# A change to a kernel

A Trainium2 kernel in Tile for eight cores. Each change is traced through the code before it is run; then its result is given, and at the end why.

## The inputs

From the reference program:

~~~python
D_MODEL = 1024
BATCH = 1
SEQ = 256
DEPTH = 1
DEC_BATCH = 1
DEC_SEQ = 1024
PAST_LEN = 128
HEAD_DIM = 64
A_HEADS = 8
A_KV_HEADS = 2
A_WINDOW = 128
B_GROUPS = ((128, 1), (512, 4), (2048, 16))
B_HEADS_PER_GROUP = 4
B_HEADS = B_HEADS_PER_GROUP * len(B_GROUPS)
N_BIAS_HEADS = A_HEADS + B_HEADS
REL_BUCKETS = 32
REL_MAX_DISTANCE = 1024
D_FF = 4 * D_MODEL
A_Q = A_HEADS * HEAD_DIM
A_KV = A_KV_HEADS * HEAD_DIM
B_W = B_HEADS * HEAD_DIM
B_OUT = B_HEADS_PER_GROUP * HEAD_DIM
IN_COLS = A_Q + 2 * A_KV + 3 * B_W + 2 * D_MODEL
RMS_EPS = 1e-6
NEG_INF = -1e30
kernel_name = 'hybrid_gated_window_dilated_encoder'
_drawn_inputs = setup_float32
def setup_float32(seed: int = 0) -> dict:
    key = jax.random.key(0)
    ks = jax.random.split(key, 14)
    def nrm(k, shape, scale):
        return scale * jax.random.normal(k, shape, jnp.float32)
    return {
        'x_prompt': nrm(ks[0], (BATCH, SEQ, D_MODEL), 1.0),
        'x_sample': nrm(ks[1], (DEC_BATCH, DEC_SEQ, D_MODEL), 1.0),
        'rel_bias': nrm(ks[2], (REL_BUCKETS, N_BIAS_HEADS), 0.5),
        'g_mix': 1.0 + nrm(ks[3], (DEPTH, D_MODEL), 0.05),
        'w_in': nrm(ks[4], (DEPTH, D_MODEL, IN_COLS), D_MODEL ** -0.5),
        'b_gate': nrm(ks[5], (DEPTH, 2 * D_MODEL), 0.1),
        'w_branch_a': nrm(ks[6], (DEPTH, A_Q, D_MODEL), A_Q ** -0.5),
        'w_branch_b': nrm(ks[7], (DEPTH, B_OUT, D_MODEL), B_OUT ** -0.5),
        'w_out': nrm(ks[8], (DEPTH, D_MODEL, D_MODEL), D_MODEL ** -0.5),
        'attn_sink': nrm(ks[9], (DEPTH, A_HEADS), 0.5),
        'g_mlp': 1.0 + nrm(ks[10], (DEPTH, D_MODEL), 0.05),
        'w_up': nrm(ks[11], (DEPTH, D_MODEL, D_FF), D_MODEL ** -0.5),
        'w_down': nrm(ks[12], (DEPTH, D_FF, D_MODEL), D_FF ** -0.5),
        'g_final': 1.0 + nrm(ks[13], (D_MODEL,), 0.05),
    }
def setup_float32(seed=0):
    import zlib
    import numpy as np
    out = dict(_drawn_inputs(seed))
    spreads = {}
    factors = {'g_mix': 6.058, 'b_gate': 8.0, 'attn_sink': 8.0, 'g_mlp': 4.64}
    for name, (base, spread) in spreads.items():
        noise = np.random.default_rng([zlib.crc32(name.encode()), seed]).standard_normal(out[name].shape)
        drawn = base * np.exp(spread * noise) if base else spread * noise
        out[name] = __import__('jax').numpy.asarray(drawn.astype(out[name].dtype))
    for name, factor in factors.items():
        out[name] = (out[name] * factor).astype(out[name].dtype)
    return out
def setup_inputs():
    return {k: jnp.asarray(v).astype(jnp.bfloat16) for k, v in setup_float32(0).items()}
~~~

## The kernel

This version passes the check below. Parts that the changes do not touch are left out, as marked.

~~~python
import numpy as np
import ml_dtypes
from concourse import mybir
import concourse.bass as bass
from concourse.masks import make_identity
from concourse.replica_groups import get_cc_xor_peer_info
BF = mybir.dt.bfloat16
F16 = mybir.dt.float16
F32 = mybir.dt.float32
ACT = mybir.ActivationFunctionType
ALU = mybir.AluOpType
GROUPS = [list(range(8))]
D = 1024
W = 512
# ... lines 15 to 25 left out
def _lines():
    d = np.arange(W) - C
    out = np.zeros((33, 9, W), np.float32)
    def put(i, steps, valid, scale):
        b = _bucket(steps * scale)
# ... lines 31 to 46 left out
def kernel(tc, ins, outs):
    nc = tc.nc
    xs_d, xp_d = ins["x_sample"][0], ins["x_prompt"][0]
    w_in, w_a, w_b, w_o = ins["w_in"][0], ins["w_branch_a"][0], ins["w_branch_b"][0], ins["w_out"][0]
# ... lines 51 to 56 left out
    lines_d = nc.dram_tensor("bias_lines", [8, W], BF)
    pid = nc.sync.partition_id()
    pa = nc.scalar.partition_id()
    as_, aj_ = pa % 2, pa // 2
    pg = nc.gpsimd.partition_id()
    from contextlib import ExitStack
    with ExitStack() as st, nc.allow_non_contiguous_dma(reason="small vectors"):
        cst = st.enter_context(tc.sbuf_pool(name="cst", bufs=1))
        wk = st.enter_context(tc.sbuf_pool(name="wk", bufs=1))
        rg = st.enter_context(tc.sbuf_pool(name="rg", bufs=1))
        ps = st.enter_context(tc.psum_pool(name="ps", bufs=1))
        L0 = 81920
        def pmm(*a, **k):
            return tc.keep_in_program_order(nc.tensor.matmul(*a, **k))
# ... lines 71 to 77 stand in the diff
            return ps.tile([128, 512], F32, name="pmm", tag="mm", bufs=2)
        def p_s():
            return ps.tile([128, 512], F32, name="pss", tag="s", bufs=2)
        xo1 = cst.tile([128, D], BF, name="xo1")
        xo2 = cst.tile([32, D], BF, name="xo2")
        nc.sync.dma_start(out=xo1[:], in_=xs_d[bass.ds(pid * 128, 128), :])
        nc.sync.dma_start(out=xo2[:], in_=xp_d[bass.ds(pid * 32, 32), :])
        tab = cst.tile([33, 4], BF, name="tab")
        nc.vector.memset(tab[:], 1.0)
        oneh = rg.tile([33, 8 * W], BF, name="oneh", offset=L0 + 40960)
        snk_b = cst.tile([128, 1], BF, name="snk_b")
        vec = cst.tile([8, 128], BF, name="vec")
        vec2 = cst.tile([24, 128], BF, name="vec2")
        vdma = nc.gpsimd.dma_start(out=vec[0:8, :], in_=ins["g_mix"][0].rearrange("(a b) -> a b", b=128))
        ident = cst.tile([128, 128], BF, name="ident")
        make_identity(nc, ident[:])
        for out, in_ in ((tab[0:32, 0:1], ins["rel_bias"][:, bass.ds(pa, 1)]),
                         (tab[0:32, 1:4], ins["rel_bias"][:, bass.ds(aj_ + 8, 3, step=4)]),
                         (oneh[:, 0:2 * W], onehot_d[:, bass.ds((1 - as_) * W, 2 * W)])):
            tc.keep_in_program_order(nc.scalar.dma_start(out=out, in_=in_))
        warm = cst.tile([128, 1], F32, name="warm")
        nc.vector.memset(warm[:], 0.0)
        tc.keep_in_program_order(nc.scalar.activation(warm[:], warm[:], ACT.Square))
        tc.keep_in_program_order(nc.sync.dma_start(out=oneh[:, 2 * W:8 * W], in_=onehot_d[:, 3 * W:9 * W]))
        ident16 = cst.tile([128, 128], F16, name="ident16")
        nc.vector.tensor_copy(ident16[:], ident[:])
        ident2 = cst.tile([128, 128], BF, name="ident2")
        nc.vector.tensor_scalar_mul(ident2[:], ident[:], 2.0)
        mhalf = cst.tile([128, 1], F32, name="mhalf")
        nc.vector.memset(mhalf[:], -0.5)
        zer = cst.tile([128, 512], BF, name="zer")
        nc.vector.memset(zer[:], 0.0)
        slots = list(range(10)) + list(range(10)) + list(range(10, 17)) + [0, 1, 2]
        nxt = [0]
        def wchunk():
            n = nxt[0]
            nxt[0] += 1
            return rg.tile([128, 4096], BF, name=f"ch{n}", offset=8192 * slots[n])
        def load(out, in_, after=()):
            d = nc.sync.dma_start(out=out, in_=in_)
            tc.keep_in_program_order(d)
            hold_for(d, after)
            return d
        def hold_for(d, after):
            for e in after:
# ... lines 123 to 133 stand in the diff
            t = wchunk()[:].rearrange("p (k f) -> p k f", k=8)
# ... lines 135 to 142 stand in the diff
            pmm(pz[:, :], lhsT=zer[:, 0:128], rhs=zer[:], start=True, stop=True)
        pvv = p_tr()
        ptp(pvv[:, 0:8], vec[:], ident[0:8, 0:8])
        gT = cst.tile([128, 8], BF, name="gT")
        nc.vector.tensor_copy(gT[:], pvv[:, 0:8])
        LN = []
        lines = rg.tile([128, 2, W], BF, name="lines", offset=L0 + 53248)
        for t in range(2):
            pl = p_s()
            for c in range(4):
                i = 4 * t + c
                pmm(pl[32 * c:32 * c + 32, :], lhsT=tab[:, LINE_COL[i]:LINE_COL[i] + 1].to_broadcast([33, 32]), rhs=oneh[:, i * W:(i + 1) * W], start=True, stop=True, tile_position=(0, 32 * c))
            LN.append((lines[:, t, :], pl))
        for x, p, c0 in ((xo1, 128, 0), (xo2, 32, 128)):
            junk = wk.tile([128, D], BF, name="junk", tag="junk", bufs=1)
            ss = wk.tile([128, 2], F32, name="ss", tag="ss", bufs=2)
            rs = wk.tile([128, 1], F32, name="rs", tag="rs", bufs=2)
            if p == 128:
                nc.vector.tensor_tensor_reduce(out=junk[0:p, 0:480], in0=x[:, 0:480], in1=x[:, 0:480], scale=1.0, scalar=0.0, op0=ALU.mult, op1=ALU.add, accum_out=ss[0:p, 0:1])
                gp(nc.scalar.activation(junk[0:p, 480:D], x[:, 480:D], ACT.Square, accum_out=ss[0:p, 1:2]))
                gp(nc.gpsimd.tensor_scalar(rs[0:p], ss[0:p, 0:1], ss[0:p, 1:2], EPS * D, op0=ALU.add, op1=ALU.add))
            else:
                gp(nc.scalar.activation(junk[0:p], x[:], ACT.Square, accum_out=ss[0:p, 0:1]))
                gp(nc.gpsimd.tensor_scalar(rs[0:p], ss[0:p, 0:1], EPS * D, None, op0=ALU.add))
            gp(nc.gpsimd.tensor_tensor(out=rs[0:p], in0=rs[0:p], in1=mhalf[0:p], op=ALU.pow))
            xh = rg.tile([128, D], F16, name="xh", tag="xh", bufs=2, offset=L0 + 49152)
            nc.vector.tensor_scalar(xh[0:p], x[:], rs[0:p], 32.0, op0=ALU.mult, op1=ALU.mult)
            if p == 32:
                pz = p_mm()
                for _ in range(4):
                    pmm(pz[:, :], lhsT=zer[:, 0:128], rhs=zer[:], start=True, stop=True)
            for h in range(2):
                pt = p_tr(F16)
                for k in range(4):
                    kk = 4 * h + k
# ... lines 178 to 186 stand in the diff
        def skew(li, f0, nf):
            return bass.AP(tensor=lines_d, offset=li * W + C + f0 - 127, ap=[[1, 128], [1, nf]])
        flip = cst.tile([128, 128], BF, name="flip")
        nc.gpsimd.memset(flip[:], 0.0)
        nc.gpsimd.affine_select(out=flip[:], in_=flip[:], compare_op=ALU.not_equal, fill=1.0, base=-127, pattern=[[1, 128]], channel_multiplier=1)
        snd1 = rg.tile([128, 8, 480], F16, name="snd1", offset=L0)
        send = cst.tile([128, 8, 160], BF, name="send")
        gp(nc.gpsimd.memset(snd1[64:128, :, 80:160], 0.0))
        gp(nc.gpsimd.memset(send[64:128, :, 80:160], 0.0))
        gq = nc.gpsimd
        TR = rg.tile([128, 1664], BF, name="TR", offset=L0 + 36864)
        TT = cst.tile([128, 1664], BF, name="TT")
        def multi(li, f0, nl, nf):
# ... lines 200 to 212 stand in the diff
        r1 = rg.tile([128, 8, 480], F16, name="r1", offset=L0 + 11520)
        r2 = rg.tile([128, 8, 240], F16, name="r2", offset=L0 + 19200)
        def rd(h, out, in_):
            if h == 0:
                return nc.scalar.copy(out, in_)
            return nc.vector.tensor_copy(out, in_)
        def qkv(pc):
            for _ in qkv_steps(pc):
                pass
            return qdone[pc]
        qdone = {}
        def qkv_steps(pc):
            last = qdone[pc] = []
            pq = p_s() if pc < 8 and pc % 2 else p_mm()
            for m in range(2):
                if m:
# ... lines 229 to 280 stand in the diff
        QC = rg.tile([128, 768], F16, name="QC", offset=L0 + 23040)
        QK23 = rg.tile([128, 3, 640], F16, name="QK23", offset=L0 + 24576)
# ... lines 283 to 300 stand in the diff
                nc.vector.tensor_copy(QK23[:, c, 0:512].rearrange("p (r f) -> p r f", r=8), v[:, c, :, 0:64])
            for c in range(3):
                nc.vector.tensor_copy(QK23[:, c, 512:640].rearrange("p (r f) -> p r f", r=8), v[:, c, :, 64:80])
            pt = p_tr(F16)
            for a in range(5):
                src = QK23[:, 2, a:512:4] if a < 4 else QK23[:, 2, 512:640]
                ptp(pt[:, 128 * a:128 * a + 128], src, ident16[:])
            nc.scalar.copy(V23[:], pt[:, 0:640].rearrange("p (a f) -> p a f", a=5))
        evac_ctr = [0]
        def evac(dst, src):
            evac_ctr[0] += 1
            if evac_ctr[0] % 3 == 0:
                nc.vector.tensor_copy(dst, src)
            else:
                nc.scalar.copy(dst, src)
        def p_transpose(P, nk, dg):
            pt = p_tr(F32)
            for i in range(nk):
                pmm(pt[:, 128 * i:128 * i + 128], lhsT=P[:, 128 * i:128 * i + 128], rhs=dg[:], start=True, stop=True)
            PT = rg.tile([128, 4, 128], BF, name="PT", tag="PT", bufs=4, offset=L0 + 32768)
            evac(PT[:, 0:nk, :], pt[:, 0:128 * nk].rearrange("p (n f) -> p n f", n=nk))
            return PT
        def diag(col):
# ... lines 324 to 329 stand in the diff
        def a_geom(b):
            prompt = b >= 8
            q0, nblk = (b - 8, 2) if prompt else (b, 8)
            lo, hi = max(q0 - 1, 0), min(q0 + 1, nblk - 1)
            nk = hi - lo + 1
            n = 128 * nk
            return prompt, q0, lo, hi, nk, n, 128 * (lo - (q0 - 1))
        def a_s(b):
            prompt, q0, lo, hi, nk, n, f0 = a_geom(b)
            sp = p_s()
            if prompt:
# ... lines 341 to 355 stand in the diff
            stT[b] = p_transpose(P, nk, dg)
        def a_v(b):
            prompt, q0, lo, hi, nk, n, f0 = a_geom(b)
            PT = stT.pop(b)
            o = oB if b // 4 != 1 else oA
            c = 128 * (b % 4)
            for i in range(nk):
                pmm(o[0:64, c:c + 128], lhsT=VV[:, (8 if prompt else 0) + lo + i, 0:64], rhs=PT[:, i, :], start=(i == 0), stop=(i == nk - 1))
            if b == 3 or b == 7:
                nc.vector.tensor_copy(send[0:64, b - 3:b + 1, 0:128], o[0:64, :].rearrange("p (c f) -> p c f", c=4))
        mB = cst.tile([128, 8], F32, name="mB")
        mR0 = cst.tile([128, 4], F32, name="mR0")
        stt = cst.tile([128, 8, 2], BF, name="stt")
        denB = cst.tile([128, 8], F32, name="denB")
        P1 = rg.tile([128, 4, 512], BF, name="P1", offset=L0 + 46080)
        PR = rg.tile([128, 4, 384], BF, name="PR", offset=L0 + 50176)
        def b1_geom(b):
            lo = max(128 * b - 64, 0)
            hi = min(128 * b + 192, 512)
            return lo, hi - lo, lo - (128 * b - 64)
        def s_b1(b):
            lo, n, f0 = b1_geom(b)
            sp = p_s()
# ... lines 379 to 401 stand in the diff
        def joint1():
            nc.vector.tensor_copy(stt[:, :, 1], denB[:])
            q1, q2 = p_s(), p_s()
            for b in range(4):
                pmm(q1[0:2, 128 * b:128 * b + 128], lhsT=stt[:, b, :], rhs=ident[:], start=True, stop=True)
            for a in range(4):
                pmm(q2[0:2, a:512:4], lhsT=stt[:, 4 + a, :], rhs=ident[:], start=True, stop=True)
            t1 = wk.tile([2, 512], BF, name="mrow", tag="mrow")
            nc.scalar.copy(t1[:], q1[0:2, :])
            t2 = wk.tile([2, 512], BF, name="mrow2", tag="mrow2")
            nc.vector.tensor_copy(t2[:], q2[0:2, :])
            stJ.extend((t1, t2))
        def joint2():
            t1, t2 = stJ
            cb = p_s()
            for b in range(4):
                pmm(cb[:, 2 * b:2 * b + 2], lhsT=t2[:, 128 * b:128 * b + 128], rhs=ident[0:2, 0:2], start=True, stop=True)
            for a in range(4):
                pmm(cb[:, 8 + 2 * a:10 + 2 * a], lhsT=t1[:, a:512:4], rhs=ident[0:2, 0:2], start=True, stop=True)
            cx = wk.tile([128, 8, 2], F32, name="cx", tag="cx")
            nc.vector.tensor_copy(cx[:], cb[:, 0:16].rearrange("p (i c) -> p i c", c=2))
            nM = wk.tile([128, 8], F32, name="nM", tag="nM")
            ex = wk.tile([128, 2, 8], F32, name="ex", tag="ex")
            dn = wk.tile([128, 8], F32, name="dnB", tag="dnB")
            nc.vector.tensor_tensor(out=nM[:], in0=stt[:, :, 0], in1=cx[:, :, 0], op=ALU.min)
            nc.vector.tensor_tensor(out=ex[:, 0, :], in0=nM[:], in1=stt[:, :, 0], op=ALU.subtract)
            nc.vector.tensor_tensor(out=ex[:, 1, :], in0=nM[:], in1=cx[:, :, 0], op=ALU.subtract)
            nc.scalar.activation(ex[:], ex[:], ACT.Exp)
            nc.vector.tensor_tensor(out=nM[:], in0=ex[:, 0, :], in1=denB[:], op=ALU.mult)
            nc.vector.tensor_tensor(out=dn[:], in0=ex[:, 1, :], in1=cx[:, :, 1], op=ALU.mult)
            nc.vector.tensor_tensor(out=dn[:], in0=nM[:], in1=dn[:], op=ALU.add)
            nc.vector.reciprocal(dn[:], dn[:])
            nc.vector.tensor_tensor(out=wB[:], in0=ex[:, 0, :], in1=dn[:], op=ALU.mult)
        def pv_init():
            pmm(oB[64:128, :], lhsT=zer[:, 0:64], rhs=zer[:], start=True, stop=False, skip_group_check=True, tile_position=(0, 64))
        def t_b1(b):
            stT["b", b] = p_transpose(P1[:, b, :], b1_geom(b)[1] // 64, diag(wB[:, b:b + 1]))
        def v_b1(b):
            lo, n, f0 = b1_geom(b)
            PT = stT.pop(("b", b))
            for i in range(n // 64):
                pmm(oB[64:128, 128 * b:128 * b + 128], lhsT=VV[:, lo // 64 + i, 64:128], rhs=PT[:, i, :], start=False, stop=False, skip_group_check=True, tile_position=(0, 64))
        def t_r(a):
            stT["r", a] = p_transpose(PR[:, a, :], 3, diag(wB[:, 4 + a:5 + a]))
# ... lines 446 to 452 stand in the diff
            return nc.vector.tensor_copy(send[64:128, :, 0:64], oB[64:128, :].rearrange("p (c f) -> p c f", c=8))
        def p_s_():
            S = rg.tile([128, 512], F32, name="SA", tag="SA", bufs=3, offset=L0 + 36864)
            m1 = wk.tile([128, 3], F32, name="mP", tag="mP")
            sp = p_s()
# ... lines 458 to 474 stand in the diff
        def p_v():
            PT = stT.pop("p")
            vs = [VV[:, 8, 64:128], VV[:, 9, 64:128], V23[:, 4, 0:64], V23[:, 4, 64:128]]
            for i in range(4):
                pmm(oA[64:128, 0:128], lhsT=vs[i], rhs=PT[:, i, :], start=(i == 0), stop=(i == 3), tile_position=(0, 64))
            nc.vector.tensor_copy(send[0:64, :, 128:160], oB[0:64, 0:256].rearrange("p (c f) -> p c f", c=8))
            nc.scalar.copy(send[64:128, :, 64:80], oA[64:128, 0:128].rearrange("p (c f) -> p c f", c=8))
        gt = cst.tile([128, 16, 160], BF, name="gt")
        def gate_steps(m0):
            pg_ = p_mm()
            for i in range(2):
                if i:
                    yield
                m_ = m0 + i
                for k in range(8):
                    pmm(pg_[:, 160 * i:160 * i + 160], lhsT=gch[m_ // 4][:, k, 128 * (m_ % 4):128 * (m_ % 4) + 128],
                                     rhs=hT[:, k, :], start=(k == 0), stop=(k == 7))
            for i in range(2):
# ... lines 493 to 502 stand in the diff
                yield
        filler = qkv_fill()
# ... lines 505 to 532 stand in the diff
        for a in range(4):
            s_r(a)
            more()
            if a % 2:
                f()
        p_s_()
        joint1()
        f()
        p_t()
        joint2()
        f(2)
        p_v()
        pv_init()
        seq = [x for i in range(4) for x in ((t_b1, v_b1, i), (t_r, v_r, i))]
        for i in range(len(seq) + 2):
            if i < len(seq):
                seq[i][0](seq[i][2])
# ... lines 550 to 556 stand in the diff
        for h, t in enumerate((wbr0, wbr1)):
            tv = t[:].rearrange("p (k f) -> p k f", k=4)
            load(tv[0:64], w_a[256 * h:256 * h + 256, :].rearrange("(k p) f -> p k f", p=64))
            if h == 0:
                load(tv[64:128], w_b.rearrange("(k p) f -> p k f", p=64))
            brc.append(tv)
        oc = []
        for h in range(2):
            tv = wchunk()[:].rearrange("p (k f) -> p k f", k=4)
            for q in range(4):
                r0 = 512 * h + 128 * q
                load(tv[:, q, :], w_o[r0:r0 + 128, :])
            oc.append(tv)
        upc, dnc = [], []
        for g in range(8):
            tv = wchunk()[:].rearrange("p (k f) -> p k f", k=8)
            for h in range(4):
                load(tv[:, 2 * h:2 * h + 2, :], w_up[256 * h:256 * h + 256, 512 * g:512 * g + 512].rearrange("(k p) f -> p k f", p=128))
            upc.append(tv)
        gf = cst.tile([128, 512], BF, name="gf")
        gfp = cst.tile([128, 256], BF, name="gfp")
        blk1 = cst.tile([128, 128], F32, name="blk1")
        blk2 = cst.tile([128, 128], F32, name="blk2")
        for c in range(2):
            load(gf[64 * c:64 * c + 64, :], ins["g_final"][None, 512 * c:512 * c + 512].to_broadcast([64, 512]))
        for c in range(4):
            load(gfp[32 * c:32 * c + 32, :], ins["g_final"][None, 256 * c:256 * c + 256].to_broadcast([32, 256]))
        load(blk1[:], blk_d[:, :])
        load(blk2[:], blk6_d[:, :])
        mg = cst.tile([128, 8, 160], BF, name="mg")
        for m0 in (0, 3, 6):
            nm = min(3, 8 - m0)
            ua, ub = p_mm(), p_s()
            for i in range(nm):
# ... lines 591 to 594 left out
                for R in range(8):
                    nc.tensor.matmul(oa, lhsT=brc[R // 4][0:64, R % 4, ms], rhs=recv[0:64, R, :], start=(R == 0), stop=(R == 7))
                for par in range(2):
                    for j in range(4):
                        nc.tensor.matmul(ob[:, par:160:2], lhsT=brc[0][64:128, j, ms], rhs=recv[64:128, 2 * j + par, 0:80], start=(j == 0), stop=(j == 3))
            n = 160 * nm
            ta = wk.tile([128, 480], BF, name="ta", tag="ta", bufs=2)
            tb = wk.tile([128, 480], BF, name="tb", tag="tb", bufs=2)
            nc.vector.scalar_tensor_tensor(out=ta[:, :n], in0=gt[:, m0:m0 + nm, :].rearrange("p a f -> p (a f)"), scalar=1.0, in1=ua[:, :n], op0=ALU.add, op1=ALU.mult)
            nc.vector.scalar_tensor_tensor(out=tb[:, :n], in0=gt[:, 8 + m0:8 + m0 + nm, :].rearrange("p a f -> p (a f)"), scalar=1.0, in1=ub[:, :n], op0=ALU.add, op1=ALU.mult)
            nc.vector.tensor_tensor(out=mg[:, m0:m0 + nm, :].rearrange("p a f -> p (a f)"), in0=ta[:, :n], in1=tb[:, :n], op=ALU.add)
        x2g = cst.tile([128, 8, 160], BF, name="x2g")
        x2b = cst.tile([128, 8, 160], BF, name="x2b")
        for m0 in (0, 3, 6):
# ... lines 609 to 618 left out
            for i in range(nm):
                nc.scalar.mul(x2g[:, m0 + i, :], px[:, 160 * i:160 * i + 160], hg[:, m0 + i:m0 + i + 1])
            nc.vector.tensor_scalar_mul(x2b[:, m0:m0 + nm, :].rearrange("p a f -> p (a f)"), px[:, :160 * nm], 0.5)
        xr1 = cst.tile([128, 2, 512], BF, name="xr1")
        xr2 = cst.tile([128, 256], BF, name="xr2")
        pt = p_tr()
        for g in range(2):
            for k in (0, 4, 1, 5, 2, 6, 3, 7):
                c = k // 4
                o = 512 * g + 128 * (k % 4)
                nc.tensor.transpose(pt[64 * c:64 * c + 64, o:o + 128], x2b[:, k, 64 * g:64 * g + 64], ident[:], tile_position=(0, 64 * c))
        nc.scalar.copy(xr1[:].rearrange("p g f -> p (g f)"), pt[:])
        pt = p_tr()
        for k in range(8):
            c = k // 2
            nc.tensor.transpose(pt[32 * c:32 * c + 32, 128 * (k % 2):128 * (k % 2) + 128], x2b[:, k, 128:160], ident[:], tile_position=(0, 32 * c))
        nc.scalar.copy(xr2[:], pt[:, 0:256])
        def ssum(src, n, ss):
            junk = wk.tile([128, 512], BF, name="junk2", tag="junk2", bufs=2)
            return nc.scalar.activation(junk[:, :n], src, ACT.Square, accum_out=ss)
        def cross(ones, ss, n):
            pr = ps.tile([128, 512], F32, name="oA", tag="oA", bufs=1)
            nc.tensor.matmul(pr[:, 0:n], lhsT=ones[:], rhs=ss, start=True, stop=True)
            return pr
        ms = wk.tile([128, 3], F32, name="ms", tag="ms")
# ... lines 644 to 646 left out
        rr = wk.tile([128, 3], F32, name="rr", tag="rr")
        pr = cross(blk2, ms[:, 0:2], 2)
        nc.tensor.matmul(pr[:, 2:3], lhsT=blk1[:], rhs=ms[:, 2:3], start=True, stop=True)
        nc.vector.tensor_scalar(rr[:], pr[:, 0:3], 1.0 / D, EPS, op0=ALU.mult, op1=ALU.add)
        nc.vector.reciprocal(rr[:], rr[:])
        for g in range(8):
            tv = wchunk()[:].rearrange("p (k f) -> p k f", k=4)
            for q in range(4):
                r0 = 512 * g + 128 * q
                load(tv[:, q, :], w_dn[r0:r0 + 128, :])
            dnc.append(tv)
        aT = cst.tile([128, 32, 160], BF, name="aT")
        for m0 in range(0, 32, 3):
# ... lines 660 to 666 left out
            ur = wk.tile([128, 480], BF, name="ur", tag="ur", bufs=2)
            nc.scalar.activation(ur[:, :n], pu[:, :n], ACT.Relu)
            nc.vector.tensor_tensor(out=aT[:, m0:m0 + nm, :].rearrange("p a f -> p (a f)"), in0=ur[:, :n], in1=ur[:, :n], op=ALU.mult)
        ally = [rg.tile([128, 8, 512], BF, name="ally0", offset=8192 * 3), rg.tile([128, 8, 512], BF, name="ally1", offset=8192 * 4),
                rg.tile([128, 8, 256], BF, name="ally2", offset=8192 * 5)]
# ... lines 672 to 695 left out
        def finish(cc, g):
# ... lines 697 to 702 left out
            al, sem = ally[g], cc.sems[g]
            for arm in tc.SwitchCoreId([mybir.EngineType.Pool, mybir.EngineType.SP]):
                r = arm.logical % 8
                to, rid, mask = route(arm, r)
                cc.remote_dma(al[:, r, :], y[:], remote_sem=sem, pid=to, routing_id=rid, dma_engine_mask=mask)
                if r == 0:
                    cc.wait_inc(sem, sum(route(arm, q)[2].bit_count() for q in range(8)), acquire=[al[:]])
# ... lines 710 to 715 left out
        with tc.collective(replica_groups=GROUPS, shared_outs=[a[:] for a in ally], sems=3) as cc:
# ... lines 717 to 723 left out
~~~

## The check

Each version is built for the chip and then run in the instruction-level simulator with its race detector on. The run must end, and the outputs must be finite and agree with the reference within bounds. A version can fail by a data race, a semaphore race, a deadlock, NaN or inf, wrong values, a read of memory that it has not written, or a refusal by the build. The simulator fills memory that was never written with NaN and refuses most reads of bytes that still belong to an earlier tile. Tile gives a tile its slot at its first write; tiles of one tag take their slots in the order in which the code first writes them, while other ready work may be reordered; a deadlock over slots is found when the kernel is built.

## Change 1, to the kernel above

~~~diff
--- before.py
+++ after.py
@@ -71,7 +71,8 @@
         def ptp(*a, **k):
             return tc.keep_in_program_order(nc.tensor.transpose(*a, **k))
         def gp(d):
-            return tc.keep_in_program_order(d)
+            tc.keep_in_program_order(d)
+            return d
         def p_tr(dt=BF):
             return ps.tile([128, 512 if dt == F32 else 1024], dt, name="ptr", tag="tr", bufs=2)
         def p_mm():
@@ -123,11 +124,11 @@
                 tc.add_manual_dep(d.ins, e.ins.name, mybir.DependencyInfo(mybir.DependencyClass.Sync, mybir.DependencyReason.DATA), reason="keep the DMA queue short for the exchange")
         qcols = [(0, 256), (512, 768), (1536, 2304), (1024, 1280), (1792, 2048), (2560, 2816)]
         qch = []
-        def load_q(g, after=()):
+        def load_q(g, after=(), first=0):
             t = wchunk()[:].rearrange("p (a k f) -> p a k f", a=2, k=8)
             for i, c0 in enumerate(qcols[g]):
                 for h in range(2):
-                    load(t[:, i, 4 * h:4 * h + 4, :], w_in[512 * h:512 * h + 512, c0:c0 + 256].rearrange("(k p) f -> p k f", p=128), after)
+                    load(t[:, i, 4 * h:4 * h + 4, :], w_in[512 * h:512 * h + 512, c0:c0 + 256].rearrange("(k p) f -> p k f", p=128), after if 2 * i + h >= first else ())
                 qch.append(t[:, i])
         gch = []
         def load_g(g, after=()):
@@ -135,8 +136,7 @@
             for h in range(4):
                 load(t[:, 2 * h:2 * h + 2, :], w_in[256 * h:256 * h + 256, 3072 + 512 * g:3584 + 512 * g].rearrange("(k p) f -> p k f", p=128), after)
             gch.append(t)
-        for g in range(4):
-            load_q(g)
+        load_q(0)
         hT = cst.tile([128, 8, 160], F16, name="hT")
         for _ in range(12):
             pz = p_mm()
@@ -178,9 +178,11 @@
                     ptp(pt[:, p * k:p * k + p], xh[0:p, 128 * kk:128 * kk + 128], ident16[0:p, 0:p])
                 nc.vector.tensor_tensor(out=hT[:, 4 * h:4 * h + 4, c0:c0 + p], in0=pt[:, 0:4 * p].rearrange("p (k f) -> p k f", k=4),
                                         in1=gT[:, 4 * h:4 * h + 4].unsqueeze(2).to_broadcast([128, 4, p]), op=ALU.mult)
-        for o, pl in LN:
-            gp(nc.scalar.copy(o, pl[:]))
-        gp(nc.gpsimd.dma_start(out=lines_d.rearrange("(t c) w -> c t w", c=4), in_=lines[0:128:32]))
+        lc = [gp(nc.scalar.copy(o, pl[:])) for o, pl in LN]
+        lw = gp(nc.gpsimd.dma_start(out=lines_d.rearrange("(t c) w -> c t w", c=4), in_=lines[0:128:32]))
+        load_q(1, lc, 2)
+        load_q(2, [lw], 0)
+        load_q(3)
         for out, in_ in ((vec2[0:8, :], ins["g_mlp"][0].rearrange("(a b) -> a b", b=128)), (vec2[8:24, :], ins["b_gate"][0].rearrange("(a b) -> a b", b=128)),
                          (snk_b[:], ins["attn_sink"][:, bass.ds(pg, 1)].to_broadcast([128, 1]))):
             tc.keep_in_program_order(nc.gpsimd.dma_start(out=out, in_=in_))
@@ -200,13 +202,14 @@
             return bass.AP(tensor=lines_d, offset=li * W + C + f0 - 127, ap=[[1, 128], [W, nl], [1, nf]])
         gp(gq.dma_start(out=TR[:, 0:384], in_=skew(2, -128, 384)))
         gp(gq.dma_start(out=TR[:, 384:896].rearrange("p (a f) -> p a f", a=2), in_=multi(0, -64, 2, 256)))
-        gp(gq.dma_start(out=TR[:, 896:1024], in_=skew(4, -1, 128)))
-        gp(gq.dma_start(out=TR[:, 1024:1280].rearrange("p (a f) -> p a f", a=2), in_=multi(3, 0, 2, 128)))
-        gp(gq.dma_start(out=TR[:, 1280:1664].rearrange("p (a f) -> p a f", a=3), in_=multi(5, 0, 3, 128)))
+        gp(gq.dma_start(out=TR[:, 896:1152].rearrange("p (a f) -> p a f", a=2), in_=multi(4, 0, 2, 128)))
+        gp(gq.dma_start(out=TR[:, 1152:1280], in_=skew(3, 0, 128)))
+        gp(gq.dma_start(out=TR[:, 1280:1408], in_=skew(4, -1, 128)))
+        gp(gq.dma_start(out=TR[:, 1408:1664].rearrange("p (a f) -> p a f", a=2), in_=multi(6, 0, 2, 128)))
         TA = TT[:, 0:384]
         T1 = TT[:, 384:896].rearrange("p (a k) -> p k a", a=2)
-        T2 = [TT[:, 1024:1280].rearrange("p (a k) -> p a k", a=2), TT[:, 896:1152].rearrange("p (a k) -> p a k", a=2)]
-        T3, TP2, TP3 = TT[:, 1280:1408], TT[:, 1408:1536], TT[:, 1536:1664]
+        T23 = [TT[:, 896:1280], TT[:, 1024:1408]]
+        TP = TT[:, 1408:1664]
         nsink = cst.tile([128, 1], F32, name="nsink")
         gp(nc.gpsimd.tensor_scalar(nsink[:], snk_b[:], -1.0, None, op0=ALU.mult))
         snd2 = rg.tile([128, 8, 240], F16, name="snd2", offset=L0 + 7680)
@@ -229,52 +232,48 @@
                     yield
                 for k in range(8):
                     pmm(pq[:, 160 * m:160 * m + 160], lhsT=qch[pc][:, k, 128 * m:128 * m + 128], rhs=hT[:, k, :], start=(k == 0), stop=(k == 7))
-            split = True
             for hf in range(2):
                 src = pq[64 * hf:64 * hf + 64, 0:320]
-                e = hf if split else pc % 2
-                if pc < 2:
-                    last[:] = [rd(e, snd1[0:64, 4 * pc + hf:4 * pc + hf + 3:2, 0:160], src.rearrange("p (m f) -> p m f", m=2))]
-                elif pc == 2:
-                    rd(e, snd1[0:64, 4 * hf, 160:480], src)
-                    last[:] = [nc.vector.tensor_copy(snd1[0:64, 4 * hf + 1:4 * hf + 4, 160:480], snd1[0:64, 4 * hf, 160:480].unsqueeze(1).to_broadcast([64, 3, 320]))]
-                elif pc in (4, 5):
-                    c = 160 * (pc - 3)
-                    for m in range(2):
-                        d = 4 * m + 2 * hf
-                        last.append(rd(e, snd1[64:128, d:d + 2, c:c + 160], src[:, 160 * m:160 * m + 160].unsqueeze(1).to_broadcast([64, 2, 160])))
-                else:
-                    if pc == 3:
-                        o, c = snd1[64:128], 0
+                if pc == 2:
+                    rd(hf, snd1[0:64, 4 * hf, 160:480], src)
+                    rd(hf, snd1[0:64, 4 * hf + 1, 160:480], snd1[0:64, 4 * hf, 160:480])
+                    last.append(nc.vector.tensor_copy(snd1[0:64, 4 * hf + 2:4 * hf + 4, 160:480], snd1[0:64, 4 * hf, 160:480].unsqueeze(1).to_broadcast([64, 2, 320])))
+                    continue
+                for m in range(2):
+                    sm = src[:, 160 * m:160 * m + 160]
+                    d = 4 * m + 2 * hf
+                    if pc < 2:
+                        o, sm = snd1[0:64, 4 * pc + 2 * m + hf, 0:160], sm
+                    elif pc in (4, 5):
+                        c = 160 * (pc - 3)
+                        o, sm = snd1[64:128, d:d + 2, c:c + 160], sm.unsqueeze(1).to_broadcast([64, 2, 160])
                     else:
-                        r0 = 64 * ((pc - 6) % 2)
-                        o, c = snd2[r0:r0 + 64], 80 * ((pc - 6) // 2)
-                    for m in range(2):
-                        d = 4 * m + 2 * hf
-                        last.append(rd(e, o[:, d:d + 2, c:c + 80], src[:, 160 * m:160 * m + 160].rearrange("p (i two) -> p two i", two=2)))
-        def exchange(dst, src):
-            with tc.collective(replica_groups=GROUPS, shared_outs=[dst[:]], sems=1) as cc:
-                (rsem,) = cc.sems
-                inc = cc.remote_dma_broadcast_einops(dst[:], src[:], remote_sem=rsem, rearrange="R P S F -> S P R F")
-                cc.wait_inc(rsem, inc, acquire=[dst[:]])
+                        r0, c = 64 * ((pc - 6) % 2), 80 * ((pc - 6) // 2)
+                        o, sm = (snd1[64:128, d:d + 2, 0:80] if pc == 3 else snd2[r0:r0 + 64, d:d + 2, c:c + 80]), sm.rearrange("p (i two) -> p two i", two=2)
+                    last.append(rd(m, o, sm))
+        def exchange(i, dst, src):
+            inc = cc.remote_dma_broadcast_einops(dst, src, remote_sem=cc.sems[i], rearrange="R P S F -> S P R F")
+            cc.wait_inc(cc.sems[i], inc, acquire=[dst])
         recv = cst.tile([128, 8, 160], BF, name="recv")
-        done = [qkv(pc) for pc in range(6)]
-        exchange(r1, snd1)
+        coll = tc.collective(replica_groups=GROUPS, shared_outs=[r1[:], r2[:], recv[:]], sems=4)
+        cc = coll.__enter__()
+        for pc in range(3):
+            qkv(pc)
+        exchange(0, r1[0:64], snd1[0:64])
+        for pc in range(3, 6):
+            qkv(pc)
+        exchange(1, r1[64:128], snd1[64:128])
         load_q(4)
-        load_q(5, done[4] + done[5])
-        done = []
-        for pc in range(6, 8):
-            qkv(pc)
-        pvv = p_tr()
-        ptp(pvv[:, 0:24], vec2[:], ident[0:24, 0:24])
+        load_q(5, qdone[4] + qdone[5])
+        def flips(ps_):
+            for lo, hi in ps_:
+                pl = p_s()
+                pmm(pl[:, 0:hi - lo], lhsT=flip[:], rhs=TR[:, lo:hi], start=True, stop=True)
+                nc.scalar.copy(TT[:, lo:hi], pl[:, 0:hi - lo])
+        flips(((0, 384),))
+        qkv(6)
         hg = cst.tile([128, 8], F32, name="hg")
-        nc.vector.tensor_scalar_mul(hg[:], pvv[:, 0:8], 0.5)
         hb = cst.tile([128, 16], F32, name="hb")
-        nc.vector.tensor_scalar_mul(hb[:], pvv[:, 8:24], 0.5)
-        for i, (lo, hi) in enumerate(((0, 384), (384, 896), (896, 1280), (1280, 1664))):
-            pl = p_s()
-            pmm(pl[:, 0:hi - lo], lhsT=flip[:], rhs=TR[:, lo:hi], start=True, stop=True)
-            nc.scalar.copy(TT[:, lo:hi], pl[:, 0:hi - lo])
         load_g(0)
         load_g(1)
         load_g(2)
@@ -283,18 +282,28 @@
         VP = rg.tile([128, 256], F16, name="VP", offset=L0 + 28416)
         VV = rg.tile([128, 10, 128], F16, name="VV", offset=L0 + 28928)
         V23 = rg.tile([128, 5, 128], F16, name="V23", offset=L0 + 31488)
-        def prep1():
+        def prep_a():
+            nc.gpsimd.tensor_copy(QC[0:64, 512:768].rearrange("p (r f) -> p r f", r=8), r1[0:64, :, 128:160])
+            nc.gpsimd.tensor_copy(VP[0:64].rearrange("p (r f) -> p r f", r=8), r1[0:64, :, 448:480])
+            pt = p_tr(F16)
+            for i in range(8):
+                ptp(pt[:, 64 * i:64 * i + 64], r1[0:64, i, 320:448], ident16[0:64, 0:64])
+            rd(1, VV[:, 0:8, 0:64], pt[:, 0:512].rearrange("p (a f) -> p a f", a=8))
+        def prep_ap():
+            pt = p_tr(F16)
+            for i in range(2):
+                ptp(pt[:, 64 * i:64 * i + 64], VP[0:64, 128 * i:128 * i + 128], ident16[0:64, 0:64])
+            rd(0, VV[:, 8:10, 0:64], pt[:, 0:128].rearrange("p (a f) -> p a f", a=2))
+        def prep_b():
             nc.vector.tensor_copy(QC[64:128, 0:512].rearrange("p (r f) -> p r f", r=8), r1[64:128, :, 0:64])
-            nc.vector.tensor_copy(QC[64:128, 512:640].rearrange("p (r f) -> p r f", r=8), r1[64:128, :, 64:80])
-            nc.vector.tensor_copy(QC[0:64, 512:768].rearrange("p (r f) -> p r f", r=8), r1[0:64, :, 128:160])
-            nc.vector.tensor_copy(VP[:].rearrange("p (r f) -> p r f", r=8), r1[:, :, 448:480])
-            for g in range(3):
-                pt = p_tr(F16)
-                n = 4 if g < 2 else 2
-                for i in range(n):
-                    src = r1[:, 4 * g + i, 320:448] if g < 2 else VP[:, 128 * i:128 * i + 128]
-                    ptp(pt[:, 128 * i:128 * i + 128], src, ident16[:])
-                rd(g % 2, VV[:, 4 * g:4 * g + n, :], pt[:, 0:128 * n].rearrange("p (a f) -> p a f", a=n))
+            nc.gpsimd.tensor_copy(QC[64:128, 512:640].rearrange("p (r f) -> p r f", r=8), r1[64:128, :, 64:80])
+            nc.gpsimd.tensor_copy(VP[64:128].rearrange("p (r f) -> p r f", r=8), r1[64:128, :, 448:480])
+        def prep_bv():
+            pt = p_tr(F16)
+            for i in range(10):
+                src = r1[64:128, i, 320:448] if i < 8 else VP[64:128, 128 * i - 1024:128 * i - 896]
+                ptp(pt[:, 64 * i:64 * i + 64], src, ident16[64:128, 64:128])
+            rd(0, VV[:, :, 64:128], pt[:, 0:640].rearrange("p (a f) -> p a f", a=10))
         def prep2():
             v = r2[:].rearrange("p r (c f) -> p c r f", c=3)
             for c in range(3):
@@ -324,6 +333,16 @@
             dg = wk.tile([128, 128], BF, name="dg", tag="dg", bufs=4)
             nc.vector.tensor_scalar_mul(dg[:], ident[:], col)
             return dg
+        def diag_inv(col):
+            dg = wk.tile([128, 128], BF, name="dg", tag="dg", bufs=4)
+            nc.vector.reciprocal(col, col)
+            nc.vector.tensor_scalar_mul(dg[:], ident[:], col)
+            return dg
+        SAa = [rg.tile([128, 386], F32, name="SAa0", offset=L0 + 53248), rg.tile([128, 386], F32, name="SAa1", offset=L0 + 54816), cst.tile([128, 386], F32, name="SAa2")]
+        PAa = [rg.tile([128, 386], BF, name=f"PAa{i}", offset=L0 + o) for i, o in enumerate((44032, 44832, 56384))]
+        for t in SAa:
+            gp(nc.gpsimd.memset(t[:, 1:2], 3.0e38))
+            gp(nc.gpsimd.tensor_copy(t[:, 0:1], nsink[:]))
         oA = ps.tile([128, 512], F32, name="oA", tag="oA", bufs=1)
         oB = ps.tile([128, 512], F32, name="oB", tag="oB", bufs=1)
         stA, stT = {}, {}
@@ -341,15 +360,12 @@
                 pmm(sp[:, 0:n], lhsT=QC[0:64, 512 + 128 * q0:640 + 128 * q0], rhs=r1[0:64, :, 288:320], start=True, stop=True)
             else:
                 pmm(sp[:, 0:n], lhsT=r1[0:64, b, 0:128], rhs=r1[0:64, lo:hi + 1, 160:288], start=True, stop=True)
-            S = rg.tile([128, 512], F32, name="SA", tag="SA", bufs=3, offset=L0 + 36864)
-            nc.vector.tensor_copy(S[:, n:n + 1], nsink[:])
+            S, P = SAa[b % 3], PAa[b % 3]
             m = wk.tile([128, 1], F32, name="mA", tag="mA", bufs=4)
-            nc.vector.tensor_tensor_reduce(out=S[:, 0:n], in0=sp[:, 0:n], in1=TA[:, f0:f0 + n], scale=-0.125, scalar=nsink[:], op0=ALU.add, op1=ALU.min, accum_out=m[:])
-            P = rg.tile([128, 512], BF, name="PA", tag="PA", bufs=3, offset=L0 + 43008)
+            nc.vector.tensor_tensor_reduce(out=S[:, 2:2 + n], in0=sp[:, 0:n], in1=TA[:, f0:f0 + n], scale=-0.125, scalar=nsink[:], op0=ALU.add, op1=ALU.min, accum_out=m[:])
             den = wk.tile([128, 1], F32, name="denA", tag="denA", bufs=4)
-            nc.scalar.activation(P[:, 0:n + 1], S[:, 0:n + 1], ACT.Exp, bias=m[:], scale=-1.0, accum_out=den[:])
-            nc.vector.reciprocal(den[:], den[:])
-            stA[b] = P, diag(den[:])
+            nc.scalar.activation(P[:, 0:n + 2], S[:, 0:n + 2], ACT.Exp, bias=m[:], scale=-1.0, accum_out=den[:])
+            stA[b] = P[:, 2:], diag_inv(den[:])
         def a_t(b):
             nk = a_geom(b)[4]
             P, dg = stA.pop(b)
@@ -379,23 +395,18 @@
             pmm(sp[:, 0:2 * n], lhsT=QC[64:128, 128 * b:128 * b + 128], rhs=r1[64:128, lo // 64:(lo + n) // 64, 160:288], start=True, stop=True)
             S = rg.tile([128, 512], F32, name="SA", tag="SA", bufs=3, offset=L0 + 36864)
             nc.vector.tensor_tensor_reduce(out=S[:, 0:2 * n].rearrange("p (k a) -> p k a", a=2), in0=sp[:, 0:2 * n].rearrange("p (k a) -> p k a", a=2), in1=T1[:, f0:f0 + n, :],
-                                           scale=-0.125, scalar=3.0e38, op0=ALU.add, op1=ALU.min, accum_out=mB[:, b:b + 1])
-            nc.vector.tensor_copy(stt[:, b, 0:1], mB[:, b:b + 1])
+                                           scale=-0.125, scalar=3.0e38, op0=ALU.add, op1=ALU.min, accum_out=stt[:, b, 0:1])
             nc.scalar.activation(P1[:, b, 0:2 * n], S[:, 0:2 * n], ACT.Exp, bias=stt[:, b, 0:1], scale=-1.0, accum_out=denB[:, b:b + 1])
         def s_r(a):
-            rho, hi = a % 2, a // 2
+            hi = a // 2
             sp = p_s()
-            spv = sp[:, 0:256].rearrange("p (a f) -> p a f", a=2)
-            kk = QK23[0:64, 1, 0:512].rearrange("p (n c) -> p c n", c=4)[:, rho::2, :]
-            pmm(spv, lhsT=QK23[0:64, 0, a:512:4], rhs=kk, start=True, stop=True)
+            for c, o in ((a % 2, 256), (a % 2 + 2, 0)) if hi == 0 else ((a % 2, 256), (a % 2 + 2, 128)):
+                pmm(sp[:, o:o + 128], lhsT=QK23[0:64, 0, a:512:4], rhs=QK23[0:64, 1, c:512:4], start=True, stop=True)
+            o = 128 if hi == 0 else 0
+            pmm(sp[:, o:o + 128], lhsT=QK23[64:128, 0, a:512:4], rhs=QK23[64:128, 1, a:512:4], start=True, stop=True)
             S = rg.tile([128, 512], F32, name="SA", tag="SA", bufs=3, offset=L0 + 36864)
-            nc.vector.tensor_tensor_reduce(out=S[:, 0:256].rearrange("p (a f) -> p a f", a=2), in0=spv, in1=T2[hi], scale=-0.125, scalar=3.0e38,
-                                           op0=ALU.add, op1=ALU.min, accum_out=mR0[:, a:a + 1])
-            sp = p_s()
-            pmm(sp[:, 0:128], lhsT=QK23[64:128, 0, a:512:4], rhs=QK23[64:128, 1, a:512:4], start=True, stop=True)
-            nc.vector.tensor_tensor_reduce(out=S[:, 256:384], in0=sp[:, 0:128], in1=T3, scale=-0.125, scalar=mR0[:, a:a + 1],
-                                           op0=ALU.add, op1=ALU.min, accum_out=mB[:, 4 + a:5 + a])
-            nc.vector.tensor_copy(stt[:, 4 + a, 0:1], mB[:, 4 + a:5 + a])
+            nc.vector.tensor_tensor_reduce(out=S[:, 0:384], in0=sp[:, 0:384], in1=T23[hi], scale=-0.125, scalar=3.0e38,
+                                           op0=ALU.add, op1=ALU.min, accum_out=stt[:, 4 + a, 0:1])
             nc.scalar.activation(PR[:, a, :], S[:, 0:384], ACT.Exp, bias=stt[:, 4 + a, 0:1], scale=-1.0, accum_out=denB[:, 4 + a:5 + a])
         wB = cst.tile([128, 8], F32, name="wB")
         stJ = []
@@ -446,7 +457,8 @@
         def v_r(a):
             rho, last = a % 2, a == 3
             PT = stT.pop(("r", a))
-            vs = [V23[:, rho, 0:64], V23[:, rho + 2, 0:64], V23[:, a, 64:128]]
+            lo_, hi_, v3 = V23[:, rho, 0:64], V23[:, rho + 2, 0:64], V23[:, a, 64:128]
+            vs = [hi_, v3, lo_] if a < 2 else [v3, hi_, lo_]
             for i in range(3):
                 pmm(oB[64:128, a:512:4], lhsT=vs[i], rhs=PT[:, i, :], start=False, stop=(last and i == 2), skip_group_check=True, tile_position=(0, 64))
         def fin_b():
@@ -458,17 +470,16 @@
             pmm(sp[:, 0:256], lhsT=QC[64:128, 512:640], rhs=r1[64:128, :, 288:320], start=True, stop=True)
             nc.vector.tensor_tensor_reduce(out=S[:, 0:256].rearrange("p (k a) -> p k a", a=2), in0=sp[:, 0:256].rearrange("p (k a) -> p k a", a=2), in1=T1[:, 64:192, :], scale=-0.125, scalar=3.0e38,
                                            op0=ALU.add, op1=ALU.min, accum_out=m1[:, 0:1])
-            for g, T in ((0, TP2), (1, TP3)):
-                sp = p_s()
+            sp = p_s()
+            for g in range(2):
                 r0 = 64 * g
-                pmm(sp[:, 0:128], lhsT=QK23[r0:r0 + 64, 0, 512:640], rhs=QK23[r0:r0 + 64, 1, 512:640], start=True, stop=True)
-                nc.vector.tensor_tensor_reduce(out=S[:, 256 + 128 * g:384 + 128 * g], in0=sp[:, 0:128], in1=T, scale=-0.125, scalar=m1[:, g:g + 1],
-                                               op0=ALU.add, op1=ALU.min, accum_out=m1[:, g + 1:g + 2])
-            P = rg.tile([128, 512], BF, name="PA", tag="PA", bufs=3, offset=L0 + 43008)
+                pmm(sp[:, 128 * g:128 * g + 128], lhsT=QK23[r0:r0 + 64, 0, 512:640], rhs=QK23[r0:r0 + 64, 1, 512:640], start=True, stop=True)
+            nc.vector.tensor_tensor_reduce(out=S[:, 256:512], in0=sp[:, 0:256], in1=TP, scale=-0.125, scalar=m1[:, 0:1],
+                                           op0=ALU.add, op1=ALU.min, accum_out=m1[:, 2:3])
+            P = rg.tile([128, 512], BF, name="PA", tag="PA", bufs=1, offset=L0 + 43008)
             den = wk.tile([128, 1], F32, name="denA", tag="denA", bufs=4)
             nc.scalar.activation(P[:], S[:], ACT.Exp, bias=m1[:, 2:3], scale=-1.0, accum_out=den[:])
-            nc.vector.reciprocal(den[:], den[:])
-            stA["p"] = P, diag(den[:])
+            stA["p"] = P, diag_inv(den[:])
         def p_t():
             P, dg = stA.pop("p")
             stT["p"] = p_transpose(P, 4, dg)
@@ -493,10 +504,10 @@
                 nc.scalar.activation(gt[:, m0 + i, :], pg_[:, 160 * i:160 * i + 160], ACT.Tanh, bias=hb[:, m0 + i:m0 + i + 1], scale=0.5)
         fill = []
         def qkv_fill():
-            for pc in range(8, 12):
+            for pc in range(7, 12):
                 yield from qkv_steps(pc)
                 yield
-            exchange(r2, snd2)
+            exchange(2, r2[:], snd2[:])
             load_g(3, qdone[10] + qdone[11])
             for m in range(0, 16, 2):
                 yield from gate_steps(m)
@@ -505,28 +516,33 @@
         def f(n=1):
             for _ in range(n):
                 next(filler, None)
-        f(2)
-        prep1()
+        prep_a()
         todo = []
         def more(n=1):
             for _ in range(n):
                 if todo:
                     fn, b = todo.pop(0)
                     fn(b)
-        for i in range(4):
+        for i in range(10):
             a_s(i)
-            s_b1(i)
             if i > 0:
                 a_t(i - 1)
-            f()
+            f(2)
             if i > 1:
                 a_v(i - 2)
-        for i in range(4, 10):
-            a_s(i)
-            if i < 6 or i % 2:
-                f()
-            a_t(i - 1)
-            a_v(i - 2)
+            if i == 1:
+                pvv = p_tr()
+                ptp(pvv[:, 0:24], vec2[:], ident[0:24, 0:24])
+                nc.vector.tensor_scalar_mul(hg[:], pvv[:, 0:8], 0.5)
+                nc.vector.tensor_scalar_mul(hb[:], pvv[:, 8:24], 0.5)
+                flips(((384, 896), (896, 1408), (1408, 1664)))
+                prep_b()
+            if i == 4:
+                prep_ap()
+            if i == 5:
+                prep_bv()
+            if i >= 6:
+                s_b1(i - 6)
             if i == 8:
                 prep2()
         todo = [(a_t, 9), (a_v, 8), (a_v, 9)]
@@ -550,7 +566,8 @@
             if i >= 2:
                 seq[i - 2][1](seq[i - 2][2])
         last_evac = fin_b()
-        exchange(recv, send)
+        exchange(3, recv[:], send[:])
+        coll.__exit__(None, None, None)
         f(99)
         wbr0, wbr1 = wchunk(), wchunk()
         brc = []
~~~

### Trace

1. Hunks in order.
- `gp` now returns `d`.
- `load_q` gains `first`. Only `load_q(0)` is issued early; groups 1 to 3 come after the line rows and hold on `lc` and `lw`.
- TR/TT blocks are reordered, giving `T23` and `TP`.
- `qkv_steps` evacuates per `m`.
- One collective stays open with four semaphores. r1 is exchanged in two partition halves.
- The flips, `hg` and `hb` move.
- `prep1` splits into four parts, some of it on GpSimd.
- Fixed `SAa`/`PAa` tiles replace rotating SA/PA in `a_s`. `diag_inv` is new.
- `s_b1` and `s_r` write their minimum straight into `stt`.
- `s_r` and `p_s_` each gather several score blocks into one PSUM tile. `v_r` is reordered.
- pc 7 joins the filler, and the block loop runs 0..9.

2. Loads. Chunk numbers still run ch0, ch1, ch2, ch3, so the slots do not change. `load_q(1, lc, 2)` holds DMAs 2 and 3 of its four on the two ACT copies. Those copies need `oneh`, whose SP load precedes all chunks. `load_q(2, [lw], 0)` makes SP wait for the Pool line write. Does `lw` need anything behind that wait? It needs `lines`, and the earlier Pool work needs xo1 and xo2, all issued before. There is no cycle.

3. Send buffers. For pc 0 and 1 the row is `4 * pc + 2 * m + hf`, which covers 0..3 and 4..7. For pc 2, hf 0 fills row 0, copies it to row 1, then to rows 2:4; hf 1 does the same from row 4. pc 3 writes columns 0:80 of the upper half, where 80:160 is memset; pc 4 and 5 write 160:320 and 320:480. For pc 11, `r0`=64 and c=160. Both halves are fully written before their exchange.

4. Exchanges. Every core sends half 0, then half 1, then r2, then recv, each on its own `cc.sems[i]`, so increments of different exchanges cannot be confused. Each reader follows a `wait_inc` that acquires that AP. `exchange(0)` comes after pc 0..2 and reads only `snd1[0:64]`; later writes go to `snd1[64:128]`. The closure's `cc` is rebound only in the final `with`, after the last call. How a collective held open over compute is lowered is not printed. No conflict is visible.

5. Filler trips. `f(2)` at i=0 runs m=0 of pc 7, then m=1 plus evacuation, stopping at the trailing yield. Hence i=0..4 finish pc 7..11, and i=5 issues `exchange(2...)` and the first gate. The `p_s()` tile of pc 7 is not interleaved with another p_s. `hb` is written at i=1, before the gates. `prep2` at i=8 follows the r2 exchange. `a_t` covers 0..8 and `a_v` 0..7, and `todo` supplies a_t 9, a_v 8 and a_v 9.

6. Prep reads. `prep_a` writes VV rows 0..7, columns 0:64, and QC[0:64,512:768]. `prep_ap` at i=4 supplies VV rows 8 and 9 before `a_v(8)`. `prep_b` at i=1 fills QC[64:128] before `s_b1(0)` at i=6. In `prep_bv`, i=8 gives VP columns 0:128 and i=9 gives 128:256; 640 f16 columns fit the 1024-column tile. Each transpose tile of `prep_a`, `prep_ap` and `prep_bv` uses one half of the rows only. GpSimd touches only SBUF here.

7. Fixed tiles, relative to L0. SAa0 is 53248..54792, SAa1 54816..56360, PAa0 44032..44804, PAa1 44832..45604, PAa2 56384..57156, below the region end 57344. P1 starts at 46080, PR ends at 53248, and PA with one buffer is 43008..44032. Older occupants `lines` and `oneh` have finished their readers earlier. With n=384, n+2=386 fits. Column 0 is nsink. Column 1 gives exp(m − 3e38)=0, so the denominator keeps the sink once. `P[:, 2:]` drops both columns.

8. Bias blocks. TT 896:1152 is lines 4 and 5, 1152:1280 line 3, 1280:1408 line 4 at −1. `T23[0]` is [4, 5, 3]. For a=0 the code puts c=2 at 0, the group-3 block at 128 and c=0 at 256, matching the old pairing (c=rho with line 3, c=rho+2 with line 4). `T23[1]` is [5, 3, 4(−1)]. For a=3 the group-3 block is at 0, c=3 at 128, c=1 at 256: also matching. `v_r` uses [hi_, v3, lo_] and [v3, hi_, lo_], consistent. TP is lines 6 and 7. Values agree.

9. `accum_out=stt[:, b, 0:1]` is a bf16 accumulator output. The operation is min, so nothing is summed in low precision. The exponent bias was the same bf16 value before. The Trainium skill does not say the form is refused; a builder check remains possible.

10. PSUM of `s_r`. For a=0, one `sp = p_s()`, one 2 KiB bank, receives `QK23[0:64, ...]` products at columns 256:384 and 0:128, then `QK23[64:128, ...]` at 128:256. Operand partitions 0 and 64 put these in different row tiles. All write partitions 0..127, hence all four quadrants of one bank. Formerly the last product had its own `sp = p_s()`. Does anything hold the third matmul until the second has drained? `pmm` gives only program order on TensorE. The skill's tensor-engine page says matmuls of distinct row groups run concurrently, starting about 4 ns apart, and its PSUM page says different row tiles may not access one bank at the same time: a collision, measured between row tiles in one bank × quadrant. Nothing separates the two.

11. `p_s_` has the same shape: g=0 uses rows 0:64 into columns 0:128, then g=1 uses rows 64:128 into 128:256 of the same `sp`, with the reduction moved out from between them. Disjoint columns do not help, since the rule is per bank × quadrant. `a_s`, `s_b1` and `prep_bv` keep one row half per bank.

12. Weighing. Loads, exchanges, fills, bias order and tile space close. Four `s_r` calls and one `p_s_` put neighbouring row tiles into one bank with only issue order. `s_r(0)` meets this first. The bf16 accumulator is a weaker build risk. The forecast is a PSUM bank conflict, with doubt about whether the simulator reports a conflict within TensorE.

Verdict before the run: it fails with a data race (chance of passing: 40 in 100).

### Result

The version failed with a data race.

~~~text
concourse.bass_interp.WorkerRaceCondition: Worker process crashed during simulation: 1 (exit code 1), 2 (exit code 1), 4 (exit code 1), 5 (exit code 1), 6 (exit code 1), 7 (exit code 1), 8 (exit code 1)
Worker 1 raised bass_rust.PsumBankConflict: PSUM bank conflict (core 0): PE WRITE(pss_940) and the earlier PE WRITE(pss_940) both use PSUM bank 4, partitions 0-31, and nothing orders them: the earlier instruction is PE instruction #810 and engine PE is only synchronized with PE instructions through #764. PSUM collision: two Tensor Engine matmuls from different row tiles (stationary operands at SBUF partitions 0 and 64, tiling mode 64x128) write the same PSUM bank quadrant (partitions 0-127 and 0-127) without ordering. The PE array runs different row tiles of one tiling mode concurrently; on tr [cut]
Prior Instruction I-942 :  PE Matmult out=[dt.float32@pss_940_set:[[512, 128], [1, 128]]] in=[dt.float16@QK23_465_set+642:[[1920, 64], [4, 128]], dt.float16@QK23_465_set:[[1920, 64], [4, 128]]] start_tensor_calc=True stop_tensor_calc=True tile_size=(64, 128) tile_position=(0, 0) ldweights=False  layer=timed_kernel
Current Instruction I-943 :  PE Matmult out=[dt.float32@pss_940_set+128:[[512, 128], [1, 128]]] in=[dt.float16@QK23_465_set+123520:[[1920, 64], [4, 128]], dt.float16@QK23_465_set+122880:[[1920, 64], [4, 128]]] start_tensor_calc=True stop_tensor_calc=True tile_size=(64, 128) tile_position=(64, 0) ldweights=False  update:S[PE_88]+=3 layer=timed_kernel
Prior Instruction Traceback:
File "kernel.py", line 550, in kernel
s_r(a)
File "kernel.py", line 404, in s_r
pmm(sp[:, o:o + 128], lhsT=QK23[0:64, 0, a:512:4], rhs=QK23[0:64, 1, c:512:4], start=True, stop=True)
File "kernel.py", line 70, in pmm
return tc.keep_in_program_order(nc.tensor.matmul(*a, **k))
~~~

## Trying a fix

Step 10 found it: I-942 is the last `QK23[0:64, ...]` matmul of `s_r`, I-943 the `QK23[64:128, ...]` one, both in `pss_940`, bank 4; PE is synchronized only through #764, before #810. The message is cut. Step 11's `p_s_` needs the same separate tiles.

~~~diff
--- before.py
+++ after.py
@@ -404,7 +404,12 @@
                 pmm(sp[:, o:o + 128], lhsT=QK23[0:64, 0, a:512:4], rhs=QK23[0:64, 1, c:512:4], start=True, stop=True)
             o = 128 if hi == 0 else 0
-            pmm(sp[:, o:o + 128], lhsT=QK23[64:128, 0, a:512:4], rhs=QK23[64:128, 1, a:512:4], start=True, stop=True)
+            sg = p_s()
+            pmm(sg[:, 0:128], lhsT=QK23[64:128, 0, a:512:4], rhs=QK23[64:128, 1, a:512:4], start=True, stop=True)
+            sl = slice(0, 3, 2) if hi == 0 else slice(1, 3)
             S = rg.tile([128, 512], F32, name="SA", tag="SA", bufs=3, offset=L0 + 36864)
-            nc.vector.tensor_tensor_reduce(out=S[:, 0:384], in0=sp[:, 0:384], in1=T23[hi], scale=-0.125, scalar=3.0e38,
+            Sv, spv, Tv = [x.rearrange("p (a f) -> p a f", a=3)[:, sl, :] for x in (S[:, 0:384], sp[:, 0:384], T23[hi])]
+            nc.vector.tensor_tensor_reduce(out=Sv, in0=spv, in1=Tv, scale=-0.125, scalar=3.0e38,
+                                           op0=ALU.add, op1=ALU.min, accum_out=mR0[:, a:a + 1])
+            nc.vector.tensor_tensor_reduce(out=S[:, o:o + 128], in0=sg[:, 0:128], in1=T23[hi][:, o:o + 128], scale=-0.125, scalar=mR0[:, a:a + 1],
                                            op0=ALU.add, op1=ALU.min, accum_out=stt[:, 4 + a, 0:1])
             nc.scalar.activation(PR[:, a, :], S[:, 0:384], ACT.Exp, bias=stt[:, 4 + a, 0:1], scale=-1.0, accum_out=denB[:, 4 + a:5 + a])
@@ -471,10 +476,10 @@
             nc.vector.tensor_tensor_reduce(out=S[:, 0:256].rearrange("p (k a) -> p k a", a=2), in0=sp[:, 0:256].rearrange("p (k a) -> p k a", a=2), in1=T1[:, 64:192, :], scale=-0.125, scalar=3.0e38,
                                            op0=ALU.add, op1=ALU.min, accum_out=m1[:, 0:1])
-            sp = p_s()
             for g in range(2):
+                sp = p_s()
                 r0 = 64 * g
-                pmm(sp[:, 128 * g:128 * g + 128], lhsT=QK23[r0:r0 + 64, 0, 512:640], rhs=QK23[r0:r0 + 64, 1, 512:640], start=True, stop=True)
-            nc.vector.tensor_tensor_reduce(out=S[:, 256:512], in0=sp[:, 0:256], in1=TP, scale=-0.125, scalar=m1[:, 0:1],
-                                           op0=ALU.add, op1=ALU.min, accum_out=m1[:, 2:3])
+                pmm(sp[:, 0:128], lhsT=QK23[r0:r0 + 64, 0, 512:640], rhs=QK23[r0:r0 + 64, 1, 512:640], start=True, stop=True)
+                nc.vector.tensor_tensor_reduce(out=S[:, 256 + 128 * g:384 + 128 * g], in0=sp[:, 0:128], in1=TP[:, 128 * g:128 * g + 128], scale=-0.125, scalar=m1[:, g:g + 1],
+                                               op0=ALU.add, op1=ALU.min, accum_out=m1[:, g + 1:g + 2])
             P = rg.tile([128, 512], BF, name="PA", tag="PA", bufs=1, offset=L0 + 43008)
             den = wk.tile([128, 1], F32, name="denA", tag="denA", bufs=4)
~~~

Each row tile now writes its own bank, and a slot is reused only after its reduction. The tag `s` has two slots; `s_r` holds two and nothing open needs a third. The block order, `T23`, `TP` and `v_r` stay; the minimum passes through `mR0` and `m1`. The strided views are a small build risk. A fault after `s_r(0)`, in the last exchanges or the values, could still be hidden, but nothing printed shows one. Chance of passing: 82 in 100.

The patched version passed the check.

The pass confirms that separate `p_s()` tiles satisfy the detector in `s_r` and `p_s_`, and that the block order, the split exchanges and the bf16 minima agree with the reference; the patched version was not run on a chip. It cures the fault, since each row tile writes its own bank. It gives up gathering the scores of both row tiles in one PSUM tile: each `s_r` call and the last stage of `p_s_` again take two chained reductions. No further place in the printed lines shows the slip.

## Why change 1 failed

The rule, in the message and on the Trainium skill's PSUM page, is that different row tiles of one tiling mode must not write one bank × quadrant at once, disjoint columns included. `pmm` fixes only issue order. Before the change, the group-3 product of `s_r` and each product of `p_s_` had its own `sp = p_s()`. A chip would be harmed: the PSUM page measured error 1004 at four or more fp32 columns per matmul, and these have 128.

The trace in hindsight. Step 10 decided it, and step 11 named the same fault in `p_s_`.

Step 5 holds on a recount: in the block loop the second step of each `f(2)` stops at the trailing yield, and by `pc < 8 and pc % 2` pc 7 does use `p_s()`. Step 1 is loose where it says that groups 1 to 3 hold on `lc` and `lw`: `load_q(3)` names no hold and only follows in SP order.

The doubt in step 12 whether the simulator reports a conflict within TensorE is settled: it does. The doubt in step 9 about the bf16 `accum_out` is settled too, as the patched version keeps it and passes. Step 4 left open how the long-held collective is lowered; the pass shows no conflict there.

To carry over. When a change gathers several matmuls into one PSUM tile, compare the start partitions of their stationary operands: different row tiles of one tiling mode, such as those at 0 and 64 here, writing one bank quadrant need more than issue order on TensorE, even with disjoint columns.
